# A change to a kernel

A Trainium2 kernel in Tile for eight cores. Each change is traced through the code before it is run; then its result is given, and at the end why.

## The inputs

From the reference program:

~~~python
D_MODEL = 1024
BATCH = 1
SEQ = 1024
DEPTH = 1
CHUNK = 64
D_MIX = D_MODEL
D_POOL = D_MIX // 2
POOL_WINDOWS = (2, 4, 8, 16)
N_POOL_GROUPS = len(POOL_WINDOWS)
POOL_GROUP = D_POOL // N_POOL_GROUPS
D_SGU = D_MIX - D_POOL
SGU_HEADS = 4
SGU_HEAD_DIM = D_SGU // SGU_HEADS
SGU_BLOCK = 128
D_IN = D_POOL + 2 * D_SGU
PEER_HEADS = 8
N_KEYS = 128
N_EXPERTS = N_KEYS * N_KEYS
PEER_TOPK = 16
D_QUERY = 256
D_HALF = D_QUERY // 2
PEER_TOKEN_BLOCK = 128
EPS = 1e-6
kernel_name = "hybrid_pool_sgu_peer_block"
_drawn_inputs = setup_float32
def setup_float32(seed: int = 0) -> dict:
    key = jax.random.key(0)
    ks = jax.random.split(key, 16)
    f32 = jnp.float32
    L, D = DEPTH, D_MODEL
    x = jax.random.normal(ks[0], (BATCH, SEQ, D), f32)
    norm1_g = 1.0 + 0.02 * jax.random.normal(ks[1], (L, D), f32)
    w_in = jax.random.normal(ks[2], (L, D, D_IN), f32) * D ** -0.5
    pool_w = jax.random.normal(ks[3], (L, N_POOL_GROUPS, POOL_GROUP, POOL_GROUP), f32) * POOL_GROUP ** -0.5
    pool_scale = 1.0 + 0.02 * jax.random.normal(ks[4], (L, D_POOL), f32)
    sgu_norm_g = 1.0 + 0.02 * jax.random.normal(ks[5], (L, D_SGU), f32)
    sgu_w = jax.random.normal(ks[6], (L, SGU_HEADS, SGU_BLOCK, SGU_BLOCK), f32) * SGU_BLOCK ** -0.5
    sgu_b = 1.0 + 0.02 * jax.random.normal(ks[7], (L, SGU_HEADS, SGU_BLOCK), f32)
    w_out = jax.random.normal(ks[8], (L, D_MIX, D), f32) * D_MIX ** -0.5
    norm2_g = 1.0 + 0.02 * jax.random.normal(ks[9], (L, D), f32)
    peer_wq = jax.random.normal(ks[10], (L, D, PEER_HEADS * D_QUERY), f32) * D ** -0.5
    peer_keys = jax.random.normal(ks[11], (L, 2, PEER_HEADS, N_KEYS, D_HALF), f32) * D_HALF ** -0.5
    peer_u = jax.random.normal(ks[12], (L, N_EXPERTS, D), f32) * D ** -0.5
    peer_v = jax.random.normal(ks[13], (L, N_EXPERTS, D), f32) * PEER_HEADS ** -0.5
    final_g = 1.0 + 0.02 * jax.random.normal(ks[14], (D,), f32)
    return {"x": x, "norm1_g": norm1_g, "w_in": w_in, "pool_w": pool_w,
            "pool_scale": pool_scale, "sgu_norm_g": sgu_norm_g, "sgu_w": sgu_w,
            "sgu_b": sgu_b, "w_out": w_out, "norm2_g": norm2_g, "peer_wq": peer_wq,
            "peer_keys": peer_keys, "peer_u": peer_u, "peer_v": peer_v,
            "final_g": final_g}
def setup_float32(seed=0):
    import zlib
    import numpy as np
    out = dict(_drawn_inputs(seed))
    spreads = {}
    factors = {'pool_scale': 11.663,
     'sgu_norm_g': 17.765,
     'sgu_b': 16.108,
     'norm2_g': 9.971,
     'final_g': 8.182}
    for name, (base, spread) in spreads.items():
        noise = np.random.default_rng([zlib.crc32(name.encode()), seed]).standard_normal(out[name].shape)
        drawn = base * np.exp(spread * noise) if base else spread * noise
        out[name] = __import__('jax').numpy.asarray(drawn.astype(out[name].dtype))
    for name, factor in factors.items():
        out[name] = (out[name] * factor).astype(out[name].dtype)
    return out
def setup_inputs():
    return {k: jnp.asarray(v).astype(jnp.bfloat16) for k, v in setup_float32(0).items()}
~~~

## The kernel

This version passes the check below. Parts that the changes do not touch are left out, as marked.

~~~python
from contextlib import ExitStack
import numpy as np
import ml_dtypes
import concourse.bass as bass
import concourse.tile as tile
from concourse import mybir
P = 128
ALL = [list(range(8))]
AF = mybir.ActivationFunctionType
OP = mybir.AluOpType
AX = mybir.AxisListType
F32 = mybir.dt.float32
BF = mybir.dt.bfloat16
I32 = mybir.dt.int32
NEG = -3.0e38
WINDOWS = (2, 4, 8, 16)
def input_shard_spec():
    c = ("core_a", "core_b", "hbm")
    return {"peer_wq": (None, None, c), "peer_keys": (None, None, c, None, None)}
def _bands():
    main = np.zeros((8, P, 4, P), np.float32)
    halo = np.zeros((8, 16, 4, 16), np.float32)
    for c in range(8):
        for g, w in enumerate(WINDOWS):
            for t in range(P):
                pos = c * P + t
                n = min(pos + 1, w)
                for s in range(t - n + 1, t + 1):
                    if s >= 0:
                        main[c, s, g, t] += 1.0 / n
                    else:
                        halo[c, 16 + s, g, t] += 1.0 / n
                main[c, t, g, t] -= 1.0
    b = ml_dtypes.bfloat16
    return main.reshape(8, P, 512).astype(b), halo.reshape(8, 16, 64).astype(b)
def kernel(tc: tile.TileContext, ins: dict, outs: list) -> None:
    nc = tc.nc
    out = outs[0]
    b16 = ml_dtypes.bfloat16
    x = ins["x"][0]
    w_in, w_out, wq = ins["w_in"][0], ins["w_out"][0], ins["peer_wq"][0]
    u_tab, v_tab = ins["peer_u"][0], ins["peer_v"][0]
    band_np, halo_np = _bands()
    band_d = nc.inline_tensor(band_np, name="band_c")
    bhalo_d = nc.inline_tensor(halo_np, name="bhalo_c")
    ident_d = nc.inline_tensor(np.eye(P, dtype=np.float32).astype(b16), name="ident_c")
    iota_i_d = nc.inline_tensor(np.tile(np.arange(P, dtype=np.int32), (P, 1)), name="iotai_c")
    TB, GT = 16, 32
    NS = 40
    ND = P - NS
    T2 = 0
    NU = ND - T2
    DD, XO = NU, NU - 64
    HN = ND - 80
    UB = 9
    iota_e_d = nc.inline_tensor(
        np.tile(np.repeat(np.arange(P, dtype=np.float32), TB), (P, 1)).astype(b16), name="iotae_c")
    sel_np = np.zeros((P, 8, P), np.float32)
    for s in range(8):
        for r in range(8):
            for a in range(16):
                sel_np[r * 16 + a, s, s * 16 + a] = 1.0
    sel_d = nc.inline_tensor(sel_np.reshape(P, 8 * P).astype(b16), name="sel_c")
    with (
        tc.sbuf_pool(name="mem", bufs=1) as mem,
        tc.psum_pool(name="ps", bufs=2) as pp,
    ):
        sizes = {F32: 4, I32: 4, BF: 2}
        cursor = {"E1": 152 * 1024, "L1": 168 * 1024, "G": 190 * 1024}
        limit = {"E1": 190 * 1024, "L1": 184 * 1024, "G": 212832}
        def at(off, shape, dt, name):
            return mem.tile(shape, dt, name=name, offset=off)
        def in_(region, shape, dt, name):
            n = int(np.prod(shape[1:])) * sizes[dt]
            off = cursor[region]
            cursor[region] = off + (n + 31) // 32 * 32
            assert cursor[region] <= limit[region], (region, name)
            return mem.tile(shape, dt, name=name, offset=off)
        x_own = in_("E1", [P, 1024], BF, "x_own")
        x_halo = in_("E1", [16, 1024], BF, "x_halo")
        ident = in_("G", [P, P], BF, "ident")
        w_in_s = at(114688, [P, 3, 8, 512], BF, "w_in_s")
        w_in_v = w_in.rearrange("(k p) (c n) -> p c k n", p=P, n=512)
        def load_w_in(c, k, n, eng=nc.sync):
            eng.dma_start(out=w_in_s[:, c, k:k + n, :], in_=w_in_v[:, c, k:k + n, :])
        vecs = in_("G", [24, P], BF, "vecs")
        load_w_in(2, 0, 2)
        load_w_in(2, 2, 2)
        nc.scalar.dma_start(out=ident[:], in_=ident_d[:, :])
        load_w_in(2, 4, 2, nc.scalar)
        nc.scalar.dma_start(out=vecs[0:8, :], in_=ins["norm1_g"][0].rearrange("(a b) -> a b", b=P))
        nc.scalar.dma_start(out=vecs[8:16, :], in_=ins["norm2_g"][0].rearrange("(a b) -> a b", b=P))
        nc.scalar.dma_start(out=vecs[16:20, :], in_=ins["pool_scale"][0].rearrange("(a b) -> a b", b=P))
        nc.scalar.dma_start(out=vecs[20:24, :], in_=ins["sgu_norm_g"][0].rearrange("(a b) -> a b", b=P))
        pid = nc.sync.partition_id()
        nc.sync.dma_start(out=x_own[:], in_=x[bass.ds(pid * P, P), :])
        nc.sync.dma_start(out=x_halo[:], in_=x[bass.ds((pid * P + 1008) % 1024, 16), :])
        load_w_in(2, 6, 2)
        sgu_w = in_("E1", [P, 4, P], BF, "sgu_w")
        nc.sync.dma_start(out=sgu_w[:], in_=ins["sgu_w"][0].rearrange("h (a r) j -> (h a) r j", r=4))
        for k in range(0, 8, 2):
            load_w_in(0, k, 2)
        band = in_("E1", [P, 512], BF, "band")
        bhalo = in_("E1", [P, 64], BF, "bhalo")
        nc.gpsimd.memset(bhalo[:], 0.0)
        nc.sync.dma_start(out=band[:], in_=band_d[bass.ds(pid, 1), :, :].rearrange("a p f -> (a p) f"))
        nc.sync.dma_start(out=bhalo[0:16, :], in_=bhalo_d[bass.ds(pid, 1), :, :].rearrange("a p f -> (a p) f"))
        pool_w = in_("E1", [P, 4, P], BF, "pool_w")
        nc.sync.dma_start(out=pool_w[:], in_=ins["pool_w"][0].rearrange("g c d -> c g d"))
        for k in range(0, 8, 2):
            load_w_in(1, k, 2)
        sgu_b = in_("E1", [P, 512], BF, "sgu_b")
        nc.sync.dma_start(
            out=sgu_b[:], in_=ins["sgu_b"][0].rearrange("h i -> (h i)").unsqueeze(0).to_broadcast([P, 512]))
        w_out_s = at(139264, [P, 8, 1024], BF, "w_out_s")
        w_out_v = w_out.rearrange("(k p) n -> p k n", p=P)
        for n, k, m in ((0, 0, 4), (0, 4, 4), (1, 0, 4), (1, 4, 2), (1, 6, 2)):
            nc.sync.dma_start(out=w_out_s[:, k:k + m, n * 512:(n + 1) * 512],
                              in_=w_out_v[:, k:k + m, n * 512:(n + 1) * 512])
        keys = at(106 * 1024, [P, 2, P], BF, "keys")
        nc.sync.dma_start(out=keys[:], in_=ins["peer_keys"][0, :, 0].rearrange("p k d -> k p d"))
        wq_s = at(96 * 1024, [P, 8, 256], BF, "wq_s")
        nc.sync.dma_start(out=wq_s[:], in_=wq.rearrange("(k p) n -> p k n", p=P))
        xs = in_("E1", [P, 1024], BF, "xs")
        u_v = u_tab.rearrange("(c i p) d -> c p i d", c=8, p=P)[bass.ds(pid, 1)].rearrange("c p i d -> (c p) i d")
        u_h = [at(16384 * n, [P, 8, 1024], BF, f"u_s{n}") for n in range(2)]
        iota_i = in_("G", [P, P], I32, "iota_i")
        EARLY = 4
        for i in range(0, EARLY, 2):
            nc.sync.dma_start(out=u_h[0][:, i:i + 2, :], in_=u_v[:, i:i + 2, :])
        nc.sync.dma_start(out=iota_i[:], in_=iota_i_d[:, :])
        nc.sync.dma_start(out=xs[64:P, :], in_=ins["norm2_g"][0].unsqueeze(0).to_broadcast([64, 1024]))
        mhalf = in_("G", [P, 1], F32, "mhalf")
        nc.gpsimd.memset(mhalf[:], -0.5)
        def rstd_of(ms, rows, nm, lo=0, eps=1e-6):
            r = in_("G", [P, 1], F32, nm + "_r")
            nc.gpsimd.tensor_scalar(r[lo:lo + rows, :], ms, eps, None, OP.add)
            nc.gpsimd.tensor_tensor(r[lo:lo + rows, :], r[lo:lo + rows, :], mhalf[lo:lo + rows, :], OP.pow)
            return r[lo:lo + rows, :]
        def keep_warm(n):
            for _ in range(n):
                pw = pp.tile([P, 512], F32, name="pw", tag="g")
                nc.tensor.matmul(pw[:], warm[:, 0:P], warm[:], start=True, stop=True)
        warm = in_("E1", [P, 512], BF, "warm")
        nc.vector.memset(warm[:], 0.0)
        wg = in_("E1", [P, 1], F32, "wg")
        nc.scalar.activation(wg[:], warm[:, 0:1], AF.Gelu_apprx_tanh)
        keep_warm(11)
        pt = pp.tile([P, 1024], BF, name="pt", tag="tr")
        nc.tensor.transpose(pt[:, 0:24], vecs[:], ident[0:24, 0:24])
        vcol = in_("G", [P, 24], F32, "vcol")
        nc.vector.tensor_copy(vcol[:], pt[:, 0:24])
        g1, g2, psc, gsg = vcol[:, 0:8], vcol[:, 8:16], vcol[:, 16:20], vcol[:, 20:24]
        junk = in_("E1", [P, 1024], BF, "junk")
        ss1 = in_("E1", [P, 2], F32, "ss1")
        nc.scalar.activation(junk[:], x_own[:], AF.Square, scale=1.0 / 32, accum_out=ss1[:, 0:1])
        nc.scalar.activation(junk[0:16, :], x_halo[:], AF.Square, scale=1.0 / 32, accum_out=ss1[0:16, 1:2])
        r1 = rstd_of(ss1[:, 0:1], P, "n1")
        r1h = in_("E1", [P, 1], F32, "r1h")
        nc.vector.memset(r1h[:], 0.0)
        nc.gpsimd.tensor_copy(r1h[0:16, :], rstd_of(ss1[0:16, 1:2], 16, "n1h"))
        xgT = in_("E1", [P, 8, 144], BF, "xgT")
        pt = pp.tile([P, 1024], BF, name="pt", tag="tr")
        for k in range(8):
            nc.tensor.transpose(pt[:, k * P:(k + 1) * P], x_own[:, k * P:(k + 1) * P], ident[:])
        for k in (0, 4):
            nc.vector.tensor_tensor(
                xgT[:, k:k + 4, 16:144], pt[:, k * P:(k + 4) * P].rearrange("p (k t) -> p k t", t=P),
                g1[:, k:k + 4].unsqueeze(2).to_broadcast([P, 4, P]), OP.mult)
        pt = pp.tile([P, 1024], BF, name="pt", tag="tr")
        for k in range(8):
            nc.tensor.transpose(pt[:, k * 16:(k + 1) * 16], x_halo[:, k * P:(k + 1) * P], ident[0:16, 0:16])
        nc.vector.tensor_tensor(
            xgT[:, :, 0:16], pt[:, 0:128].rearrange("p (k t) -> p k t", t=16),
            g1.unsqueeze(2).to_broadcast([P, 8, 16]), OP.mult)
        keep_warm(2)
        pa = pp.tile([P, 512], F32, name="pa", tag="a")
        pv = pp.tile([P, 512], F32, name="pv", tag="b")
        ph = pp.tile([P, 512], F32, name="ph", tag="b")
        pu = pp.tile([P, 512], F32, name="pu", tag="a")
        for c, pzs in ((2, (pv,)), (0, (pa, ph)), (1, (pu,))):
            for k in range(8):
                for pz in pzs:
                    lhs = xgT[:, k, 0:P] if pz is ph else xgT[:, k, 16:144]
                    nc.tensor.matmul(pz[:], lhs, w_in_s[:, c, k, :], start=k == 0, stop=k == 7)
        wsT = in_("E1", [P, 4, P], BF, "wsT")
        pt = pp.tile([P, 1024], BF, name="pt", tag="tr")
        for r in range(4):
            nc.tensor.transpose(pt[:, r * P:(r + 1) * P], sgu_w[:, r, :], ident[:])
        nc.vector.tensor_copy(wsT[:].rearrange("p h (a r) -> p r h a", r=4),
                              pt[:, 0:512].rearrange("p (r h a) -> p r h a", r=4, h=4))
        nc.vector.memset(wsT[64:128, :, 0:64], 0.0)
        vg = in_("E1", [P, 512], F32, "vg")
        nc.scalar.activation(vg[:], pv[:], AF.Gelu_apprx_tanh, scale=r1)
        st6 = in_("E1", [P, 6], F32, "st6")
        mv = in_("E1", [P, 2], F32, "mv")
        nc.vector.bn_stats(st6[:], vg[:])
        nc.vector.bn_aggr(mv[:], st6[:])
        rv = rstd_of(mv[:, 1:2], P, "nv")
        vn = in_("E1", [P, 512], BF, "vn")
        nc.vector.tensor_scalar(vn[:], vg[:], mv[:, 0:1], rv, OP.subtract, OP.mult)
        pg = pp.tile([P, 512], F32, name="pg", tag="g")
        for h in range(4):
            sl = slice(h * P, (h + 1) * P)
            nc.tensor.matmul(pg[:, sl], vn[:, sl], wsT[:, h, :], start=True, stop=True)
        gt = in_("E1", [P, 512], F32, "gt")
        for h in range(4):
            sl = slice(h * P, (h + 1) * P)
            nc.vector.scalar_tensor_tensor(gt[:, sl], pg[:, sl], gsg[:, h:h + 1], sgu_b[:, sl], OP.mult, OP.add)
        a_s = in_("E1", [P, 512], BF, "a_s")
        ah_s = in_("E1", [P, 512], BF, "ah_s")
        nc.scalar.activation(a_s[:], pa[:], AF.Copy, scale=r1)
        nc.vector.tensor_scalar(ah_s[:], ph[:], r1h[:], None, OP.mult)
        ug = in_("E1", [P, 512], BF, "ug")
        nc.scalar.activation(ug[:], pu[:], AF.Gelu_apprx_tanh, scale=r1)
        abT = in_("E1", [P, 8, P], BF, "abT")
        pd = pp.tile([P, 512], F32, name="pd", tag="a")
        for g in range(4):
            sl = slice(g * P, (g + 1) * P)
            nc.tensor.matmul(pd[:, sl], a_s[:, sl], band[:, sl], start=g == 0, stop=False)
        for g in range(4):
            nc.tensor.matmul(pd[:, g * P:g * P + 16], ah_s[:, g * P:(g + 1) * P], bhalo[:, g * 16:(g + 1) * 16],
                             start=False, stop=g == 3)
        dT = in_("E1", [P, 512], BF, "dT")
        nc.scalar.copy(dT[:], pd[:])
        py = pp.tile([P, 512], F32, name="py", tag="b")
        for g in range(4):
            sl = slice(g * P, (g + 1) * P)
            nc.tensor.matmul(py[:, sl], pool_w[:, g, :], dT[:, sl], start=True, stop=True)
        nc.vector.tensor_tensor(
            abT[:, 0:4, :], py[:].rearrange("p (g t) -> p g t", t=P),
            psc.unsqueeze(2).to_broadcast([P, 4, P]), OP.mult)
        uT = pp.tile([P, 1024], BF, name="pt", tag="tr")
        for h in range(4):
            nc.tensor.transpose(uT[:, h * P:(h + 1) * P], ug[:, h * P:(h + 1) * P], ident[:])
        nc.vector.tensor_tensor(abT[:, 4:8, :].rearrange("p h t -> p (h t)"), gt[:], uT[:, 0:512], OP.mult)
        h_s = in_("G", [P, 1024], F32, "h_s")
        ss2 = in_("E1", [P, 2], F32, "ss2")
        ph0 = pp.tile([P, 512], F32, name="ph0", tag="a")
        ph1 = pp.tile([P, 512], F32, name="ph1", tag="b")
        for n, phn in enumerate((ph0, ph1)):
            sl = slice(n * 512, (n + 1) * 512)
            nc.tensor.matmul(phn[:], ident[:], x_own[:, sl], start=True, stop=False)
            for k in range(8):
                nc.tensor.matmul(phn[:], abT[:, k, :], w_out_s[:, k, sl], start=False, stop=k == 7)
            nc.scalar.activation(junk[:, sl], phn[:], AF.Square, scale=1.0 / 32, accum_out=ss2[:, n:n + 1])
            nc.vector.tensor_copy(h_s[:, sl], phn[:])
            if n == 0:
                ms2 = in_("E1", [P, 1], F32, "ms2")
                nc.vector.tensor_scalar(ms2[:], ss2[:, 0:1], 1e-6, None, OP.add)
        r2 = rstd_of(ss2[:, 1:2], P, "n2", eps=ms2[:])
        xb = in_("E1", [P, 1024], BF, "xb")
        xbT = at(104 * 1024, [P, 8, P], BF, "xbT")
        pts = [pp.tile([P, 1024], BF, name="pt", tag=tag) for tag in ("tr", "tr", "g")]
        nc.vector.tensor_scalar(xb[:, 0:512], h_s[:, 0:512], r2, None, OP.mult)
        nc.scalar.activation(xb[:, 512:1024], ph1[:], AF.Copy, scale=r2)
        for pt, ks in ((pts[0], (0, 1, 2)), (pts[1], (5, 6, 7)), (pts[2], (3, 4))):
            for n, k in enumerate(ks):
                nc.tensor.transpose(pt[:, n * P:(n + 1) * P], xb[:, k * P:(k + 1) * P], ident[:])
        for pt, k, n in ((pts[0], 0, 3), (pts[2], 3, 2)):
            nc.vector.tensor_tensor(
                xbT[:, k:k + n, :], pt[:, 0:n * P].rearrange("p (k t) -> p k t", t=P),
                g2[:, k:k + n].unsqueeze(2).to_broadcast([P, n, P]), OP.mult)
        for n in range(3):
            nc.scalar.activation(xbT[:, 5 + n, :], pts[1][:, n * P:(n + 1) * P], AF.Copy, scale=g2[:, 5 + n:6 + n])
        xs_d = tc.dram_tile([64, 1024], BF, name="xs_d")
        xall = at(65536, [P, 8, 8, P], BF, "xall")
        Gsb = [at((96 + 8 * c) * 1024, [P, 8, 16, GT], BF, f"Gs{c}") for c in range(2)]
        Gr = [at((80 + 8 * c) * 1024, [P, 8, 16, GT], BF, f"Gr{c}") for c in range(2)]
        fin = in_("L1", [P, 1024], BF, "fin")
        lT = in_("G", [P, 3, P], BF, "lT")
        sel = in_("G", [P, 8, P], BF, "sel")
        fg = in_("G", [P, 1024], BF, "fg")
        v_s = at(112 * 1024, [P, 16, 1024], BF, "v_s")
        v_v = v_tab.rearrange("(c i p) d -> c p i d", c=8, p=P)[bass.ds(pid, 1)].rearrange("c p i d -> (c p) i d")
        iota_e = in_("L1", [P, P, TB], BF, "iota_e")
        keysT = in_("G", [P, 2, P], BF, "keysT")
        pt = pp.tile([P, 1024], BF, name="pt", tag="tr")
        for j in range(2):
            nc.tensor.transpose(pt[:, j * P:(j + 1) * P], keys[:, j, :], ident[:])
        nc.vector.tensor_copy(keysT[:].rearrange("p a b -> p (a b)"), pt[:, 0:256])
        wqT = at(107 * 1024, [P, 2, 8, P], BF, "wqT")
        for p in range(2):
            pt = pp.tile([P, 1024], BF, name="pt", tag="tr")
            for k in range(8):
                nc.tensor.transpose(pt[:, k * P:(k + 1) * P], wq_s[:, k, p * P:(p + 1) * P], ident[:])
            eng = nc.scalar.copy if p else nc.vector.tensor_copy
            eng(wqT[:, p].rearrange("p k d -> p (k d)"), pt[:])
        wk = at(100 * 1024, [P, 8, 256], BF, "wk")
        for k2 in range(4):
            pk = pp.tile([P, 2, 256], F32, name="pk", tag="a" if k2 % 2 else "b")
            for k in range(2):
                for p in range(2):
                    nc.tensor.matmul(pk[:, k, p * P:(p + 1) * P], wqT[:, p, k2 * 2 + k, :], keysT[:, p, :],
                                     start=True, stop=True)
            eng = nc.scalar.copy if k2 % 2 else nc.vector.tensor_copy
            eng(wk[:, k2 * 2:k2 * 2 + 2, :], pk[:])
        uT_s = at(32 * 1024, [P, 8, 2048], BF, "uT_s")
        def u_transpose(i):
            pt = pp.tile([P, 1024], BF, name="pt", tag="tr")
            for k in range(8):
                nc.tensor.transpose(pt[:, k * P:(k + 1) * P], u_h[i // 8][:, i % 8, k * P:(k + 1) * P], ident[:])
            eng = nc.scalar.copy if i % 3 else nc.vector.tensor_copy
            eng(uT_s[:, :, i * P:(i + 1) * P], pt[:].rearrange("p (k e) -> p k e", e=P))
        for i in range(2):
            u_transpose(i)
        cc_stack = ExitStack()
        cc = cc_stack.enter_context(
            tc.collective(replica_groups=ALL, shared_outs=[xall[:], lT[:], Gr[0][:], Gr[1][:]], sems=5))
        sems = list(cc.sems)
        inc = cc.remote_dma_broadcast_einops(
            xall[:].rearrange("p r k t -> p r (k t)"), xbT[:].rearrange("p k t -> p (k t)"),
            remote_sem=sems[0], repeat="R p f -> S p R f")
        cc.wait_inc(sems[0], inc, acquire=[xall[:]])
        nc.gpsimd.tensor_tensor(xs[64:P, :], xb[64:P, :], xs[64:P, :], OP.mult)
        def after_exchange(dst):
            nc.gpsimd.tensor_copy(dst, xall[0:1, 0:dst.shape[1], 0, 0:2])
        after_exchange(u_h[0][0:1, EARLY:8:2, 0:2])
        after_exchange(u_h[1][0:1, 0:8:2, 0:2])
        after_exchange(iota_e[0:1, 0:1, 0:2])
        after_exchange(v_s[0:1, 0:16:4, 0:2])
        after_exchange(sel[0:1, 0:1, 0:2])
        after_exchange(fg[0:1, 0:2].unsqueeze(1))
        nc.sync.dma_start(out=xs_d[:, :], in_=xs[64:P, :])
        for i in range(EARLY, 16, 2):
            nc.sync.dma_start(out=u_h[i // 8][:, i % 8:i % 8 + 2, :], in_=u_v[:, i:i + 2, :])
        nc.sync.dma_start(out=iota_e[:].rearrange("p a b -> p (a b)"), in_=iota_e_d[:, :])
        for i in range(0, 16, 4):
            nc.sync.dma_start(out=v_s[:, i:i + 4, :], in_=v_v[:, i:i + 4, :])
        nc.sync.dma_start(out=sel[:].rearrange("p a b -> p (a b)"), in_=sel_d[:, :])
        nc.sync.dma_start(out=fg[:], in_=ins["final_g"][:].unsqueeze(0).to_broadcast([P, 1024]))
        sc = at(156 * 1024, [P, 16, P], F32, "sc")
        s2b = [in_("L1", [P, P], F32, f"s2_{n}") for n in range(2)]
        t16 = in_("L1", [P, 8, 2, 16], F32, "t16")
        for q4 in range(4):
            for i in range(2 + q4, min(EARLY, 3 + q4)):
                u_transpose(i)
            pq = pp.tile([P, 512], F32, name="pq", tag="a" if q4 % 2 else "b")
            for r in range(2):
                for k in range(8):
                    nc.tensor.matmul(pq[:, r * 256:(r + 1) * 256], xall[:, q4 * 2 + r, k, :], wk[:, k, :],
                                     start=k == 0, stop=k == 7)
            nc.vector.scalar_tensor_tensor(
                sc[:, q4 * 4:(q4 + 1) * 4, :].bitcast(I32), pq[:].bitcast(I32).rearrange("p (a b) -> p a b", b=P),
                -128, iota_i[:].unsqueeze(1).to_broadcast([P, 4, P]), OP.bitwise_and, OP.bitwise_or)
            for j in range(4):
                hp = q4 * 4 + j
                h, p = hp // 2, hp % 2
                s2 = s2b[j % 2]
                nc.vector.max(t16[:, h, p, 0:8], sc[:, hp, :])
                nc.vector.match_replace(s2[:], t16[:, h, p, 0:8], sc[:, hp, :], NEG)
                nc.vector.max(t16[:, h, p, 8:16], s2[:])
        for i in range(EARLY, 16):
            u_transpose(i)
        k2b = [in_("L1", [P, 54], F32, f"k2_{n}") for n in range(2)]
        ii = in_("L1", [P, 8, 2, 16], I32, "ii")
        nc.vector.tensor_scalar(ii[:, :, 0, :], t16[:, :, 0, :].bitcast(I32), 127, 7,
                                OP.bitwise_and, OP.logical_shift_left)
        nc.vector.tensor_scalar(ii[:, :, 1, :], t16[:, :, 1, :].bitcast(I32), 127, None, OP.bitwise_and)
        mx = in_("L1", [P, 8], F32, "mx")
        nc.vector.scalar_tensor_tensor(mx[:], t16[:, :, 0, 0], 1.0, t16[:, :, 1, 0], OP.add, OP.add)
        t1m = in_("L1", [P, 8, 16], F32, "t1m")
        nc.vector.tensor_tensor(t1m[:], t16[:, :, 0, :], mx[:].unsqueeze(2).to_broadcast([P, 8, 16]), OP.subtract)
        cv = at(164 * 1024, [P, 8, 54], F32, "cv")
        ci = at(164 * 1024 + 1792, [P, 8, 54], I32, "ci")
        off = 0
        for lo, hi, nb in ((0, 1, 16), (1, 2, 8), (2, 4, 5), (4, 8, 3), (8, 16, 1)):
            na = hi - lo
            for dst, s1, s2, op in ((cv, t1m[:, :, lo:hi], t16[:, :, 1, 0:nb], OP.add),
                                (ci, ii[:, :, 0, lo:hi], ii[:, :, 1, 0:nb], OP.bitwise_or)):
                nc.vector.tensor_tensor(
                    dst[:, :, off:off + na * nb].rearrange("p h (a b) -> p h a b", b=nb),
                    s1.unsqueeze(3).to_broadcast([P, 8, na, nb]),
                    s2.unsqueeze(2).to_broadcast([P, 8, na, nb]), op)
            off += na * nb
        key = in_("L1", [P, 8, 54], F32, "key")
        nc.vector.scalar_tensor_tensor(key[:].bitcast(I32), cv[:].bitcast(I32), -16384, ci[:],
                                       OP.bitwise_and, OP.bitwise_or)
        best = in_("L1", [P, 8, 16], F32, "best")
        for h in range(8):
            k2 = k2b[h % 2]
            nc.vector.max(best[:, h, 0:8], key[:, h, :])
            nc.vector.match_replace(k2[:], best[:, h, 0:8], key[:, h, :], NEG)
            nc.vector.max(best[:, h, 8:16], k2[:])
        lists = in_("L1", [P, 3, P], BF, "lists")
        ij = in_("L1", [P, 2, P], I32, "ij")
        bb = best[:].rearrange("p h k -> p (h k)").bitcast(I32)
        nc.vector.tensor_scalar(ij[:, 0, :], bb, 7, 127, OP.logical_shift_right, OP.bitwise_and)
        nc.vector.tensor_scalar(ij[:, 1, :], bb, 127, None, OP.bitwise_and)
        nc.vector.tensor_copy(lists[:, 0:2, :], ij[:])
        eg = in_("L1", [P, 8, 16], F32, "eg")
        nc.scalar.activation(eg[:], best[:], AF.Exp, bias=1.0)
        zs = in_("L1", [P, 8], F32, "zs")
        nc.vector.tensor_reduce(zs[:], eg[:], AX.X, OP.add)
        nc.vector.reciprocal(zs[:], zs[:])
        nc.vector.tensor_tensor(lists[:, 2, :].rearrange("p (h k) -> p h k", k=16), eg[:],
                                zs[:].unsqueeze(2).to_broadcast([P, 8, 16]), OP.mult)
        lTs = in_("L1", [P, 3, P], BF, "lTs")
        for lo, hi, sem in ((0, 2, 1), (2, 3, 4)):
            pt = pp.tile([P, 1024], BF, name="pt", tag="tr")
            for j in range(lo, hi):
                nc.tensor.transpose(pt[:, j * P:(j + 1) * P], lists[:, j, :], ident[:])
            nc.vector.tensor_copy(lTs[:, lo:hi, :].rearrange("p a b -> p (a b)"), pt[:, lo * P:hi * P])
            inc = cc.remote_dma_broadcast_einops(
                lT[:, lo:hi, :].rearrange("p a t -> p (a t)"), lTs[:, lo:hi, :].rearrange("p a t -> p (a t)"),
                remote_sem=sems[sem], rearrange="R (S k) f -> S (R k) f")
            cc.wait_inc(sems[sem], inc, acquire=[lT[:, lo:hi, :]])
        act_h = [at(16384 * n, [P, 8, 8, NU], BF, f"act{n}") for n in range(2)]
        PZ = {}
        def u_block(b):
            i, hf = b // 2, b % 2
            pz = PZ[b] = pp.tile([P, 512], F32, name="pz", tag="a" if hf else "b")
            for k in range(8):
                nc.tensor.matmul(pz[:, 0:4 * NU], uT_s[:, k, i * P:(i + 1) * P],
                                 xall[:, hf * 4:hf * 4 + 4, k, 0:NU], start=k == 0, stop=k == 7)
        def u_act(b):
            i, hf = b // 2, b % 2
            nc.scalar.activation(act_h[i // 8][:, i % 8, hf * 4:hf * 4 + 4, :],
                                 PZ[b][:, 0:4 * NU].rearrange("p (r t) -> p r t", t=NU), AF.Gelu_apprx_tanh)
        for b in range(UB):
            u_block(b)
            u_act(b)
        order_stack = ExitStack()
        order_stack.enter_context(tc.manual_schedule())
        tasks, where = [], {}
        def task(name, eng, cost, deps=(), prio=0.0, fn=None, dma=None, need=None):
            tasks.append((prio, len(tasks), name, eng, cost, tuple(deps), fn, dma, need))
            where[name] = eng
        fin_at, clk = {}, dict(PE=0.0, DVE=0.0, ACT=0.0, POOL=0.0, SP=0.0)
        dma_busy = []
        def dma_end(ready, dur):
            for lo, hi in sorted(dma_busy):
                if ready + dur <= lo:
                    break
                ready = max(ready, hi)
            dma_busy.append((ready, ready + dur))
            return ready + dur
        U1 = 4 * NU * 8 * 0.000515
        VS = (32 - UB) * U1 + 6.0
        ST = 9.2
        NG = NS + T2
        ORDER = list(range(NG))
        TGT = {n: 3.0 + k * (VS + 5.5 * ST - 16.0) / NG for k, n in enumerate(ORDER)}
        idx = in_("G", [P, NG], I32, "idx")
        dots = in_("G", [P, NG], F32, "dots")
        act_s = in_("G", [P, NG], F32, "act_s")
        coef = in_("G", [P, NG], BF, "coef")
        ysp = pp.tile([P, 8, 64], F32, name="ysp", tag="tr")
        xr = [at(off * 1024, [P, 1024], BF, f"xr{off}") for off in (160, 180)]
        xq = [in_("G", [P, 1024], BF, "xq0"), in_("G", [P, 1024], BF, "xq1"),
              at(162 * 1024, [P, 1024], BF, "xq2"), at(12 * 1024, [P, 1024], BF, "xq3")]
        for x4 in xq:
            nc.gpsimd.memset(x4[:], 0.0)
        TMP = (184, 186, 188)
        slots = {"u": [(off, 0.0) for off in (14, 174, 176, 178, 184, 186)], "v": [(off, 0.0) for off in (28, 30, 164, 166, 182, 188)]}
        row, retired = {}, set()
        def take(kind, n):
            slots[kind].sort(key=lambda a: a[1])
            off = slots[kind].pop(0)[0]
            row[kind, n] = (at(off * 1024, [P, 1024], BF, f"{kind}r{n}"), off)
            return row[kind, n][0]
        def release(kind, n, when):
            off = row[kind, n][1]
            if off in TMP and when > VS - 14.0:
                retired.add(off)
            else:
                slots[kind].append((off, when))
        def slot_time(kind):
            def need():
                return min((w for _, w in slots[kind]), default=None)
            return need
        def retire_idle():
            for kind in slots:
                for s in list(slots[kind]):
                    if s[0] in TMP:
                        slots[kind].remove(s)
                        retired.add(s[0])
        def tmp_free():
            return 0.0 if len(retired) == 3 else None
        def fetch_x(k):
            if k < NG:
                n = ORDER[k]
                nc.sync.dma_start(out=xq[k % 4][:].rearrange("(q r) d -> q r d", r=32)[:, 0, :],
                                  in_=xs_d[n + XO:n + XO + 1, :].to_broadcast([4, 1024]))
        def gather(kind, n, tab):
            def fn():
                nc.gpsimd.indirect_dma_start(take(kind, n)[:], None, tab,
                                             bass.IndirectOffsetOnAxis(idx[:, n:n + 1], 0))
            return fn
        by_dve = set()
        def spread(k):
            if k < NG:
                nc.vector.stream_shuffle(xr[k % 2][:].bitcast(F32), xq[k % 4][:].bitcast(F32), [0] * 32)
                fetch_x(k + 4)
        def product(k, n):
            def fn():
                ug, x_n = row["u", n][0], xr[k % 2]
                spread(k + 1)
                if clk["ACT"] > clk["DVE"] + 2.5:
                    by_dve.add(n)
                    nc.vector.scalar_tensor_tensor(ug[:], ug[:], 1.0, x_n[:], OP.mult, OP.mult,
                                                   accum_out=dots[:, n:n + 1])
                    return 1.85
                nc.vector.tensor_tensor(ug[:], ug[:], x_n[:], OP.mult)
            return fn
        def total(n):
            def fn():
                e, ug = slice(n, n + 1), row["u", n][0]
                if n not in by_dve:
                    nc.scalar.activation(ug[:], ug[:], AF.Copy, accum_out=dots[:, e])
                nc.scalar.activation(act_s[:, e], dots[:, e], AF.Gelu_apprx_tanh)
                return 0.15 if n in by_dve else 1.2
            return fn
        def weight(n):
            def fn():
                nc.vector.tensor_tensor(coef[:, n:n + 1], act_s[:, n:n + 1], lT[:, 2, DD + n:DD + n + 1], OP.mult)
            return fn
        def combine(n):
            def fn():
                vr, c = row["v", n][0], n - T2
                for k in range(8):
                    nc.tensor.matmul(ysp[:, k, c:c + 1], vr[:, k * P:(k + 1) * P], coef[:, n:n + 1],
                                     start=True, stop=True)
            return fn
        def make_idx():
            nc.vector.scalar_tensor_tensor(idx[:], lT[:, 0, DD:P], 128.0, lT[:, 1, DD:P], OP.mult, OP.add)
            for k in range(4):
                nc.vector.tensor_copy(xq[k][0:1, 0:2], lT[0:1, 0, 0:2])
                fetch_x(k)
        fin_at["gl"], where["gl"] = 2.3, "SP"
        task("idx", "DVE", 0.4, (), -9.0, make_idx)
        task("x0", "DVE", 0.61, ("idx", "h00"), 1.5, lambda: spread(0))
        for k, n in enumerate(ORDER):
            tg = TGT[n]
            task(f"gu{n}", "POOL", 0.96, ("idx",), tg - 5.0, gather("u", n, u_tab), (0.65, 0.8, 1.5),
                 slot_time("u"))
            prev = (f"tk{ORDER[k - 1]}",) if k else ("x0",)
# ... lines 538 to 540 left out
            if n >= T2:
                task(f"gv{n}", "POOL", 0.96, ("idx",), tg + 0.5, gather("v", n, v_tab), (0.65, 0.8, 1.5),
                     slot_time("v"))
                task(f"d{n}", "PE", 0.205, (f"cf{n}", f"gv{n}"), 50.0, combine(n))
        for b in range(UB, 32):
            deps = [f"U{b - 1}"] if b > UB else []
            if b - 4 >= UB:
                deps.append(f"A{b - 4}")
            task(f"U{b}", "PE", U1, deps, 1000.0 + b, lambda b=b: u_block(b))
# ... lines 550 to 552 left out
        def g_time():
            return min(gfree) if gfree else None
        def g_time2():
            return max(gfree) if len(gfree) == 2 else None
        def g_pop():
            gfree.remove(min(gfree))
        def hots(g, part):
            def fn():
                if part == 0:
                    base = 144 if g in (1, 3) else 152
                    AB[g] = (at(base * 1024, [P, P, TB], BF, f"A{g}"),
                             at((base + 4) * 1024, [P, P, TB], BF, f"B{g}"))
                m = min(TB, ND - g * TB)
                src = lT[:, part, g * TB:g * TB + m].unsqueeze(1).to_broadcast([P, P, m])
                if part < 2:
                    nc.vector.tensor_tensor(AB[g][part][:, :, 0:m], iota_e[:, :, 0:m], src, OP.is_equal)
                else:
                    A = AB[g][0]
                    nc.vector.tensor_tensor(A[:, :, 0:m], A[:, :, 0:m], src, OP.mult)
            return fn
        def sums(g, q):
            def fn():
                A, B = AB[g]
                c, o = g // 2, g % 2 * TB
                if o == 0 and q == 0:
                    Gs[c] = Gsb[c] if c < 2 else at(96 * 1024, [P, 8, 16, TB + HN], BF, "Gs2")
                g_pop()
                PG[g, q] = pp.tile([P, 4, P], F32, name="pgm", tag="g")
                for t in range(4):
                    nc.tensor.matmul(PG[g, q][:, t, :], B[:, :, q * 4 + t], A[:, :, q * 4 + t],
                                     start=True, stop=True)
            return fn
        def sums_out(g, q):
            def fn():
                o = g % 2 * TB + q * 4
                nc.scalar.copy(Gs[g // 2][:].rearrange("p s i t -> p (s i) t")[:, :, o:o + 4],
                               PG[g, q][:].rearrange("p t f -> p f t"))
                gfree.append(clk["ACT"] + 1.0)
            return fn
        QS = (4,) * 5 + (HN // 4,)
        G_AT = (3.0, 6.5, 13.0, 17.0, VS + 8.0, VS + 18.0)
        user = {}
        for g in range(6):
# ... lines 596 to 602 left out
            for q in range(QS[g]):
# ... lines 604 to 607 left out
                task(f"so{g},{q}", "ACT", 0.48, [f"s{g},{q}"], -3.0, sums_out(g, q))
        block = {"cc": cc, "sems": sems}
        def send_gates(c):
            def fn():
                ccn, sem = block["cc"], block["sems"][(2, 3, 0)[c]]
                inc = ccn.remote_dma_broadcast_einops(
                    Gr[c][:].rearrange("p r i t -> p r (i t)"), Gs[c][:].rearrange("p s i t -> p s (i t)"),
                    remote_sem=sem, rearrange="R p S f -> S p R f")
                ccn.wait_inc(sem, inc, acquire=[Gr[c][:]])
            return fn
        for c in range(3):
# ... lines 619 to 623 left out
        def swap():
            cc_stack.close()
            Gr.append(at(32 * 1024, [P, 8, 16, TB + HN], BF, "Gr2"))
            late["Yr"] = [at((48 + 2 * s) * 1024, [P, 1024], BF, f"Yr{s}") for s in range(4)]
            late["Yr"].append(at(56 * 1024, [P, 8, 8 * HN], BF, "Yr4"))
            late["Yr5"] = [at(58 * 1024 + c.start * 2, [P, c.stop - c.start], BF, f"Yr5{n}") for n, c in enumerate(CUT)]
            late["fall"] = at(64 * 1024, [P, 8, 1024], BF, "fall")
            block["cc"] = cc_stack.enter_context(tc.collective(
                replica_groups=ALL, sems=14,
                shared_outs=[late["fall"][:], Gr[2][:]] + [y[:] for y in late["Yr"] + late["Yr5"]]))
            block["sems"] = list(block["cc"].sems)
            retire_idle()
            now = clk["POOL"]
# ... lines 637 to 639 left out
        W, Y, YS = {}, {}, {}
        FIRST = (0, 16, 32, 48, 80, 64)
        CUT = (slice(0, 512), slice(512, 768), slice(768, 1024))
        def weigh(s, n):
            def fn():
                m = HN if s == 4 else 16
                if n == 0:
                    W[s] = at((144 + 4 * (s % 2)) * 1024, [P, 16, 8, m], BF, f"W{s}")
                c, o = FIRST[s] // GT, FIRST[s] % GT
                isl = slice(n * 8, (n + 1) * 8)
                nc.vector.tensor_tensor(
                    W[s][:, isl, :, :], act_h[n][:, :, :, FIRST[s]:FIRST[s] + m],
                    Gr[c][:, :, isl, o:o + m].rearrange("p r i t -> p i r t"), OP.mult)
            return fn
        def wrow(s, i):
            return W[s][:, i].rearrange("p r t -> p (r t)")
        def v_block(s, qd):
            def fn():
                if s == 4:
                    if qd == 0:
                        Y[s] = [pp.tile([P, 4, 8 * HN], F32, name=f"yh{n}", tag="ab"[n]) for n in range(2)]
# ... lines 661 to 665 left out
                if qd == 0:
                    Y[s] = [pp.tile([P, 512], F32, name="y0", tag="a"), pp.tile([P, 512], F32, name="y1", tag="b")]
                if (s, qd) == (5, 6):
                    Y[s].append(pp.tile([P, 512], F32, name="y2", tag="b"))
# ... lines 670 to 680 left out
            def fn():
                if s == 4:
                    if n == 0:
                        YS[s] = at(186 * 1024, [P, 8, 8, HN], BF, "Ys4")
                    nc.scalar.copy(
                        YS[s][:, :, n * 4:n * 4 + 4, :].rearrange("p r k t -> p k r t"),
                        Y[s][n][:].rearrange("p k (r t) -> p k r t", t=HN))
                    return
                if n == 0:
                    YS[s] = at((186 + 2 * (s % 2)) * 1024, [P, 1024], BF, f"Ys{s}")
                sl = CUT[n] if s == 5 else slice(n * 512, (n + 1) * 512)
                nc.scalar.copy(YS[s][:, sl], Y[s][n][:, 0:sl.stop - sl.start])
            return fn
        def send_y(s, n=None):
            def fn():
                ccn = block["cc"]
                if n is None:
                    dst, src, sem = late["Yr"][s][:], YS[s][:], block["sems"][1 + s]
                else:
                    dst, src = late["Yr5"][n][:], YS[5][:, CUT[n]]
                    sem = block["sems"][(6, 11, 13)[n]]
                how = "R (S a) d -> S (R a) d"
                if s == 4:
                    src, how = src.rearrange("p r k t -> p r (k t)"), "R p S f -> S p R f"
                inc = ccn.remote_dma_broadcast_einops(dst, src, remote_sem=sem, rearrange=how)
                ccn.wait_inc(sem, inc, acquire=[dst])
            return fn
        for s in range(6):
            if True:
                for n in range(2):
                    deps = [f"send{s // 2}", f"A{15 if n == 0 and UB < 16 else 31}" if n or UB < 16 else "A16"]
                    if s >= 2:
                        deps.append(f"V{s - 2},3")
# ... lines 714 to 735 left out
        F = {}
        ROWS = {0: slice(0, 32), 1: slice(32, 64), 2: slice(64, 128)}
        LAST = slice(64, 96)
        def q_mats(q):
            def fn():
                if q == 2:
                    f0 = pp.tile([P, 1024], BF, name="pt", tag="tr")
# ... lines 743 to 748 left out
                F[q] = tuple(pp.tile([P, 512], F32, name=f"f{n}", tag="g") for n in range(2))
# ... lines 750 to 754 left out
        def p_split(n):
            def fn():
                if n == 0:
                    F["hi"] = at(156 * 1024, [P, 1024], BF, "h_hi")
                    nc.scalar.copy(F["hi"][:], h_s[:])
                else:
                    F["lo"] = at(158 * 1024, [P, 1024], BF, "h_lo")
                    nc.vector.tensor_tensor(F["lo"][:], h_s[:], F["hi"][:], OP.subtract)
            return fn
        def p_start(n):
            def fn():
                if n == 0:
                    for _ in range(2):
                        g_pop()
                    F[5] = tuple(pp.tile([P, 512], F32, name=f"f{m}", tag="gga"[m])[:, 0:c.stop - c.start]
                                 for m, c in enumerate(CUT))
                for part in ("hi", "lo"):
                    nc.tensor.matmul(F[5][n], ident[:], F[part][:, CUT[n]], start=part == "hi", stop=False)
            return fn
        def p_mats(n):
            def fn():
                nc.tensor.matmul(F[5][n], sel[:, 4, :], late["Yr5"][n][:], start=False, stop=True)
            return fn
        def p_square(n):
            def fn():
                if n == 0:
                    F["fs", 5] = in_("G", [P, 3], F32, "fs5")
                    F["fj", 5] = at(184 * 1024, [P, 1024], BF, "fj5")
                sl = CUT[n]
                nc.scalar.activation(F["fj", 5][LAST, sl], F[5][n][LAST, :], AF.Square, scale=1.0 / 32,
                                     accum_out=F["fs", 5][LAST, n:n + 1])
            return fn
        def p_gain(n):
            def fn():
                if n == 0:
                    F["hg"] = at(152 * 1024, [P, 1024], F32, "hg")
                sl = CUT[n]
                nc.vector.tensor_tensor(F["hg"][LAST, sl], F[5][n][LAST, :], fg[LAST, sl], OP.mult)
            return fn
        def p_scale(n):
            def fn():
                if n == 0:
                    F["fin"] = at(144 * 1024, [P, 1024], BF, "fin5")
                    nc.vector.tensor_scalar(F["fin"][LAST, 0:640], F["hg"][LAST, 0:640], F["r3", 5], None, OP.mult)
                else:
                    nc.scalar.activation(F["fin"][LAST, 640:1024], F["hg"][LAST, 640:1024], AF.Copy,
                                         scale=F["r3", 5])
            return fn
        def p_share():
            sem = block["sems"][12]
            inc = block["cc"].remote_dma_broadcast_einops(
                late["fall"][64:80, :, :], F["fin"][64:80, :], remote_sem=sem, repeat="R p f -> S p R f")
            block["cc"].wait_inc(sem, inc, acquire=[late["fall"][64:80, :, :]])
        def p_store():
            nc.sync.dma_start(out=out[0].rearrange("(r p) d -> p r d", r=8)[64:80, :, :],
                              in_=late["fall"][64:80, :, :])
        def y_turn(part):
            def fn():
                if part == 0:
                    F["yT"] = at(146 * 1024, [P, 8, P], BF, "yT")
                    nc.vector.memset(F["yT"][:], 0.0)
                else:
                    nc.vector.tensor_copy(F["yT"][:, :, ND:P], ysp[:, :, 0:NS])
            return fn
        def y_sum():
            with nc.allow_low_precision("rounded as the other tokens' sums"):
                nc.vector.tensor_reduce(F["yT"][:, :, 80:ND],
                                        late["Yr"][4].rearrange("p r (k t) -> p k t r", t=HN), AX.X, OP.add)
        def q_add(q, n):
            def fn():
                rows, sl = ROWS[q], slice(n * 512, (n + 1) * 512)
                nc.vector.tensor_tensor(h_s[rows, sl], F[q][n][rows, :], h_s[rows, sl], OP.add)
                if q < 2:
                    gfree.append(clk["DVE"] + 0.8)
            return fn
        def q_square(q, n):
            def fn():
                rows, sl = ROWS[q], slice(n * 512, (n + 1) * 512)
                if n == 0:
                    F["fs", q] = in_("G", [P, 2], F32, f"fs{q}")
                    F["fj", q] = at(184 * 1024, [P, 1024], BF, f"fj{q}")
                nc.scalar.activation(F["fj", q][rows, sl], h_s[rows, sl], AF.Square, scale=1.0 / 32,
                                     accum_out=F["fs", q][rows, n:n + 1])
            return fn
        def q_eps(q):
            def fn():
                rows = ROWS.get(q, LAST)
                F["ft", q] = in_("G", [P, 1], F32, f"ft{q}")
                nc.vector.tensor_scalar(F["ft", q][rows, :], F["fs", q][rows, 0:1], 1e-6, None, OP.add)
            return fn
        def p_eps(n):
            def fn():
                if n == 0:
                    F["ft", 5] = in_("G", [P, 1], F32, "ft5")
                nc.gpsimd.tensor_scalar(F["ft", 5][LAST, :], F["fs", 5][LAST, n:n + 1],
                                        F["ft", 5][LAST, :] if n else 1e-6, None, OP.add)
            return fn
        def q_rstd(q):
            def fn():
                rows = ROWS.get(q, LAST)
                n = 2 if q == 5 else 1
                F["r3", q] = rstd_of(F["fs", q][rows, n:n + 1], rows.stop - rows.start, f"nf{q}", lo=rows.start,
                                     eps=F["ft", q][rows, :])
            return fn
        def q_scale(q):
            def fn():
                rows = ROWS[q]
                nc.vector.scalar_tensor_tensor(fin[rows, :], h_s[rows, :], F["r3", q], fg[rows, :],
                                               OP.mult, OP.mult)
            return fn
        PUB = {0: ROWS[0], 1: ROWS[1], 2: slice(80, 96), 3: slice(96, 128)}
        def q_share(q):
            def fn():
                rows, sem = PUB[q], block["sems"][7 + q]
                inc = block["cc"].remote_dma_broadcast_einops(
                    late["fall"][rows, :, :], fin[rows, :], remote_sem=sem, repeat="R p f -> S p R f")
                block["cc"].wait_inc(sem, inc, acquire=[late["fall"][rows, :, :]])
            return fn
        def q_store(q):
            def fn():
                rows = PUB[q]
                eng = nc.scalar if q == 3 else nc.sync
                eng.dma_start(out=out[0].rearrange("(r p) d -> p r d", r=8)[rows, :, :],
                              in_=late["fall"][rows, :, :])
            return fn
# ... lines 880 to 919 left out
        while left:
# ... lines 921 to 961 left out
            if t[2][0] == "d":
                release("v", int(t[2][1:]), done)
        cc_stack.close()
        order_stack.close()
~~~

## The check

Each version is built for the chip and then run in the instruction-level simulator with its race detector on. The run must end, and the outputs must be finite and agree with the reference within bounds. A version can fail by a data race, a semaphore race, a deadlock, NaN or inf, wrong values, a read of memory that it has not written, or a refusal by the build. The simulator fills memory that was never written with NaN and refuses most reads of bytes that still belong to an earlier tile. Tile gives a tile its slot at its first write; tiles of one tag take their slots in the order in which the code first writes them, while other ready work may be reordered; a deadlock over slots is found when the kernel is built. The race detector takes semaphore waits and drains, with what follows from them, as order. Queue order serves between TensorE's matmuls and transposes, except in the row-tile case below; on another engine it does not order a compute instruction's write after an earlier compute instruction's read, whatever the distance. It also counts as data races, when nothing orders them, two engines on one PSUM bank and 32-partition quadrant, reads included; two matmuls from different row tiles of one tiling mode into one bank and quadrant; and two Pool instructions in which different Q7 cores both read or both write the same 16 partitions, the cores being counted from each operand's start partition. A wait on an engine's compute instruction covers its earlier compute instructions. Most reads of SBUF or PSUM bytes last written under another tensor's name are refused, padding included.

## Change 1, to the kernel above

~~~diff
--- before.py
+++ after.py
@@ -52,7 +52,7 @@
     NU = ND - T2
     DD, XO = NU, NU - 64
     HN = ND - 80
-    UB = 9
+    UB = 13
     iota_e_d = nc.inline_tensor(
         np.tile(np.repeat(np.arange(P, dtype=np.float32), TB), (P, 1)).astype(b16), name="iotae_c")
     sel_np = np.zeros((P, 8, P), np.float32)
@@ -123,6 +123,7 @@
         nc.sync.dma_start(out=wq_s[:], in_=wq.rearrange("(k p) n -> p k n", p=P))
         xs = in_("E1", [P, 1024], BF, "xs")
         u_v = u_tab.rearrange("(c i p) d -> c p i d", c=8, p=P)[bass.ds(pid, 1)].rearrange("c p i d -> (c p) i d")
+        u_rows = u_tab.rearrange("(c e) d -> c e d", c=8)[bass.ds(pid, 1)].rearrange("c e d -> (c e) d")
         u_h = [at(16384 * n, [P, 8, 1024], BF, f"u_s{n}") for n in range(2)]
         iota_i = in_("G", [P, P], I32, "iota_i")
         EARLY = 4
@@ -306,29 +307,32 @@
             u_transpose(i)
         cc_stack = ExitStack()
         cc = cc_stack.enter_context(
-            tc.collective(replica_groups=ALL, shared_outs=[xall[:], lT[:], Gr[0][:], Gr[1][:]], sems=5))
+            tc.collective(replica_groups=ALL, shared_outs=[xall[:]], sems=1))
         sems = list(cc.sems)
         inc = cc.remote_dma_broadcast_einops(
             xall[:].rearrange("p r k t -> p r (k t)"), xbT[:].rearrange("p k t -> p (k t)"),
             remote_sem=sems[0], repeat="R p f -> S p R f")
         cc.wait_inc(sems[0], inc, acquire=[xall[:]])
+        cc_stack.close()
         nc.gpsimd.tensor_tensor(xs[64:P, :], xb[64:P, :], xs[64:P, :], OP.mult)
         def after_exchange(dst):
             nc.gpsimd.tensor_copy(dst, xall[0:1, 0:dst.shape[1], 0, 0:2])
-        after_exchange(u_h[0][0:1, EARLY:8:2, 0:2])
-        after_exchange(u_h[1][0:1, 0:8:2, 0:2])
+        after_exchange(uT_s[0:1, 0, EARLY * P:].rearrange("p (a b) -> p a b", b=2 * P)[:, :, 0:2])
         after_exchange(iota_e[0:1, 0:1, 0:2])
         after_exchange(v_s[0:1, 0:16:4, 0:2])
         after_exchange(sel[0:1, 0:1, 0:2])
         after_exchange(fg[0:1, 0:2].unsqueeze(1))
         nc.sync.dma_start(out=xs_d[:, :], in_=xs[64:P, :])
         for i in range(EARLY, 16, 2):
-            nc.sync.dma_start(out=u_h[i // 8][:, i % 8:i % 8 + 2, :], in_=u_v[:, i:i + 2, :])
+            nc.sync.dma_start_transpose(out=uT_s[:, :, i * P:(i + 2) * P], in_=u_rows[i * P:(i + 2) * P, :])
         nc.sync.dma_start(out=iota_e[:].rearrange("p a b -> p (a b)"), in_=iota_e_d[:, :])
         for i in range(0, 16, 4):
             nc.sync.dma_start(out=v_s[:, i:i + 4, :], in_=v_v[:, i:i + 4, :])
         nc.sync.dma_start(out=sel[:].rearrange("p a b -> p (a b)"), in_=sel_d[:, :])
         nc.sync.dma_start(out=fg[:], in_=ins["final_g"][:].unsqueeze(0).to_broadcast([P, 1024]))
+        cc = cc_stack.enter_context(
+            tc.collective(replica_groups=ALL, shared_outs=[lT[:], Gr[0][:], Gr[1][:]], sems=5))
+        sems = list(cc.sems)
         sc = at(156 * 1024, [P, 16, P], F32, "sc")
         s2b = [in_("L1", [P, P], F32, f"s2_{n}") for n in range(2)]
         t16 = in_("L1", [P, 8, 2, 16], F32, "t16")
@@ -350,8 +354,6 @@
                 nc.vector.max(t16[:, h, p, 0:8], sc[:, hp, :])
                 nc.vector.match_replace(s2[:], t16[:, h, p, 0:8], sc[:, hp, :], NEG)
                 nc.vector.max(t16[:, h, p, 8:16], s2[:])
-        for i in range(EARLY, 16):
-            u_transpose(i)
         k2b = [in_("L1", [P, 54], F32, f"k2_{n}") for n in range(2)]
         ii = in_("L1", [P, 8, 2, 16], I32, "ii")
         nc.vector.tensor_scalar(ii[:, :, 0, :], t16[:, :, 0, :].bitcast(I32), 127, 7,
~~~

### Trace

1. The diff, hunk by hunk.
- `UB = 13`: four more U blocks before the manual schedule. It touches PSUM tags a and b, `act_h[0]`, `VS`, the task range and the weigh dependencies.
- `u_rows`: a second view of `u_tab`, [2048, 1024], offset by `pid`.
- The first collective now shares only `xall`, with one semaphore, and is closed after its wait.
- The two markers on `u_h` become one marker on `uT_s`.
- Six loads into `u_h` become six `dma_start_transpose` into `uT_s`.
- A second collective opens with `lT`, `Gr[0]`, `Gr[1]` and five semaphores.
- `u_transpose(i)` for i = 4..15 is removed.

2. Is `u_rows` the same set of rows? The old view is `"(c i p) d"`: row c*2048 + i*128 + p. The new one is `"(c e) d"`: row c*2048 + e. For i = 4 the slice is e = 512..767, which is i = 4 and 5 of the old view. The removed code wrote `uT_s[:, :, i * P:(i + 1) * P]` from `"p (k e) -> p k e"`, so uT_s[p, k, e] = u[e, k*128 + p]. The destination is [128, 8, 256] and the source [256, 1024]; the element counts agree (262144). The natural reading, 1024 columns split into 8 blocks of 128 partitions, gives the same layout. How the builder splits a three-dimensional destination is not printed, so this remains a small risk.

3. Is all of `uT_s` written before `u_block` reads it? Tiles 0 and 1 come from `for i in range(2)`. In the q4 loop, q4 = 0 gives range(2, 3), q4 = 1 gives range(3, 4), q4 = 2 gives range(4, 4), empty. Columns 0..511 are thus written by PE plus copies. The DMAs take i = 4, 6, ..., 14: columns 512..767, 768..1023, ..., 1792..2047. There is no gap and no overlap. The removed loop only repeated columns 512..2047 from buffers that are now unfilled, so no reader of those buffers is left: `u_transpose` touches only `u_h[0][:, 0:4]`.

4. Is the transpose legal? The Trainium skill's page on DMA asks for an HWDGE queue, SBUF as destination, a 2-byte dtype, a multiple of 16 partitions and 32-byte alignment. Here: `nc.sync`, `uT_s`, BF, 128 partitions and 256 rows. The base is 32 KiB, the k step 4096 bytes, the column offset i*256 bytes. All hold. All six are on SP, so there is one transposing stream.

5. Does the marker cover each DMA? `uT_s[0:1, 0, 512:]` is [1, 1536]; with b = 256 it becomes [1, 6, 256], and its slice [1, 6, 2]. `dst.shape[1]` is 6, so the source `xall[0:1, 0:6, 0, 0:2]` is [1, 6, 2]. The marked columns start at 512, 768, ..., 1792, one pair in each DMA's range. Each DMA therefore overwrites bytes that Pool wrote and waits for that copy, which itself waits for the acquired `xall`. The marker's columns are disjoint from those that ACT or DVE write for tiles 0..3. The copy is at partition 0 on both sides, so the Q7 cores agree with its neighbours at partition 0, and `xs[64:P]` is elsewhere.

6. Can transposes meet remote writes? The skill's page on hangs warns of a cycle when transposes are in flight with remote writes sent and received. Arrivals into this core's `xall` are complete before the marker. Its own sends are before the transposes in the code, and Tile serializes transposes against remote-DMA sends. The later `lT` and gate sends are traced after them, in a collective opened after the transposes. A peer could still send `lT` early only if this core had already reported itself ready. Whether that ready signal waits for the transposes is builder behaviour and not shown; the placement of the second opening is what separates the two. No cycle follows from the printed lines.

7. Do the semaphores still fit? The first collective uses `sems[0]` only. The second has five: `sems[1]` and `sems[4]` carry `lT`; `(2, 3, 0)[c]` gives 2 and 3 for the gates of c = 0 and 1. Index 0 for c = 2 is presumably used after `swap` replaces `block["sems"]` (the task lines are left out). `block` is built after the second opening, so it holds the new `cc`. `cc_stack.close()` empties the stack, and entering again is what `swap` also does. `xall` read after its collective closes has a parallel: `lT` and `Gr[0]` are read by `weigh` and `weight` after `swap` closes theirs.

8. Memory. `uT_s` is 32..64 KiB, with no earlier tile there. `u_h[1]` is now never written, so it claims nothing; `act_h[1]` at 16..27 KiB and rows at 28 and 30 KiB have one tile fewer to wait for. `act_h[0]`, 0..11264 bytes, first written by `u_act(0)`, must wait for `u_s0`, whose last reader is `u_transpose(3)`, traced in the q4 loop before. No cycle. `Gr` at 80..96 KiB lies outside `xall`, 64..80 KiB.

9. `UB = 13`. Blocks 0..12 alternate tags b and a, two slots each. After b = 12, tag b holds 10 and 12, tag a holds 9 and 11. U13 takes tag a after A9, U14 after A10, U16 after A12: all traced already. U17 has `b - 4 >= UB` with 13, so A13 is named. A middle one, U24, names A20; the last, U31, names A27. `A{15}` exists because 15 lies in 13..31, and so does A31.

10. Does the smaller `VS` break the slot bookkeeping? U1 = 4*88*8*0.000515 = 1.45, so VS = 19*1.45 + 6 = 33.6 and the threshold is 19.6. `swap` puts Gr2 over `uT_s`, so it belongs after U31, near 27 or later. A temporary row released after that has `when` above 19.6 and is retired; idle ones go through `retire_idle`. The list scheduler itself is left out, so its fit to the new times cannot be traced.

11. Weighing. No data, order or space fault was found. The riskiest new access is the transposing DMA into `uT_s`; `after_exchange(uT_s[0:1, 0, EARLY * P:]...)` orders it after the exchange, and the two collectives bracket it. Residual risks are the builder's layout for the three-dimensional destination and its handling of a transpose beside the second opening. The forecast is a pass.

Verdict before the run: it passes the check (chance of passing: 72 in 100).

### Result

The version passed the check.

## Why change 1 passed

A near version failed with a data race:

~~~text
   bass_rust.RaceCondition: Serialization hazard on a cycle of SEngines: remote DMAs cross links from each SEngine to the next, all can be in flight at once, and on at least one SEngine one of them (A) ends, writing SBUF while a crossbar transpose of its destination core can be in flight, and the next (B) starts while a transpose of its sender can. Only the links on the cycle are listed, as kind (chip's routing id, SEngine)>(chip's routing id, SEngine).
   core 2 > core 0: I-691 (complete once core 0's semaphore $102 >= 4) over Rmtv (0, 3)>(0, 2); A: transpose I-470 (complete once core 0's semaphore $123 >= 80)
[cut]
~~~

From that version to this one:

~~~diff
--- before.py
+++ after.py
@@ -308,5 +308,5 @@
         cc_stack = ExitStack()
         cc = cc_stack.enter_context(
-            tc.collective(replica_groups=ALL, shared_outs=[xall[:], lT[:], Gr[0][:], Gr[1][:]], sems=5))
+            tc.collective(replica_groups=ALL, shared_outs=[xall[:]], sems=1))
         sems = list(cc.sems)
         inc = cc.remote_dma_broadcast_einops(
@@ -314,4 +314,5 @@
             remote_sem=sems[0], repeat="R p f -> S p R f")
         cc.wait_inc(sems[0], inc, acquire=[xall[:]])
+        cc_stack.close()
         nc.gpsimd.tensor_tensor(xs[64:P, :], xb[64:P, :], xs[64:P, :], OP.mult)
         def after_exchange(dst):
@@ -330,4 +331,7 @@
         nc.sync.dma_start(out=sel[:].rearrange("p a b -> p (a b)"), in_=sel_d[:, :])
         nc.sync.dma_start(out=fg[:], in_=ins["final_g"][:].unsqueeze(0).to_broadcast([P, 1024]))
+        cc = cc_stack.enter_context(
+            tc.collective(replica_groups=ALL, shared_outs=[lT[:], Gr[0][:], Gr[1][:]], sems=5))
+        sems = list(cc.sems)
         sc = at(156 * 1024, [P, 16, P], F32, "sc")
         s2b = [in_("L1", [P, P], F32, f"s2_{n}") for n in range(2)]
~~~

The change could most easily have broken where crossbar transposes meet remote writes. Six `nc.sync.dma_start_transpose` calls now write `uT_s`. The Trainium skill's page on debugging hangs gives the rule: remote writes in flight together can close a cycle of SEngines, with a receiving core and a sending core transposing, and on trn2 that can end in a hard DMA hang.

The near version keeps one collective, opened before the transposes and sharing `xall[:], lT[:], Gr[0][:], Gr[1][:]`. Its message names a remote DMA, I-691, from core 2 to core 0, that can end while core 0's transpose I-470 is in flight. I-691 is likely a send into `lT` or a gate buffer.

The passing version closes the first collective after the `xall` exchange and opens the second, with `lT` and `Gr`, after the transposes in the code. Peers can send into those buffers only under that second collective. Likely its opening makes a core report ready only once its transposes are done; how the builder places that signal is not printed. On the arrival side, in both versions, the marker on `uT_s` reads the acquired `xall`, and each transpose overwrites a marked pair, so the exchange's arrivals are in first. The three differing hunks remove the reported cycle, so the split is what prevents it.

The trace in hindsight. Step 6 decided it: it named the cycle hazard and the placement of the second opening as what separates transposes from later sends. It left open whether the ready signal waits for the transposes; the near version's failure and this pass show that the split matters, though not by what mechanism. The pass also settles, for the simulator, the layout doubt of step 2 and the `A{15}` names of step 9. Steps 7, 9 and 10 rested partly on left-out lines: the send tasks, the A tasks and the scheduler. Recounted: U1 = 1.45, VS = 33.6, threshold 19.6, one marker with six pairs, at columns 512 to 1792.

To carry over. When crossbar transposes are added to a kernel with remote sends, check that no core can receive or send while its transposes are in flight, in particular that a collective whose buffers peers write later is opened only after the transposes.
